# A change to a kernel

A Trainium2 kernel in raw Bass. Each change is traced through the code before it is run; then its result is given, and at the end why.

## The inputs

From the reference program:

~~~python
D_MODEL = 1024
BATCH = 1
SEQ = 256
DEPTH = 2
GRID_W = 64
CTX_LEN = 256
N_MIXERS = 4
DIFF_MIXER = 0
NA_MIXER = 1
GQA_MIXER = 2
CONV_MIXER = 3
HEAD_DIM = 64
ATTN_SCALE = HEAD_DIM ** -0.5
DIFF_HEADS = D_MODEL // (2 * HEAD_DIM)
NA_HEADS = D_MODEL // HEAD_DIM
NA_WR = 8
NA_WC = 16
NA_QC = 16
NA_KC = NA_QC + NA_WC
GQA_Q_HEADS = D_MODEL // HEAD_DIM
GQA_KV_HEADS = 4
GQA_GROUP = GQA_Q_HEADS // GQA_KV_HEADS
ROPE_THETA = 10000.0
Q_BLOCK = 128
CONV_WIDTH = 3
N_EXPERTS = 16
N_GROUPS = 4
GROUP_SIZE = N_EXPERTS // N_GROUPS
GROUP_SCORE_TOPK = 2
TOPK_GROUPS = 1
TOP_K = 2
EXPERT_FF = 512
NORM_EPS = 1e-6
NEG_INF = -1e30
kernel_name = 'hybrid_interleaved_diffusion_trunk_shared_router_moe'
_drawn_inputs = setup_inputs
def setup_inputs(seed: int = 0) -> dict:
    key = jax.random.key(seed)
    keys = iter(jax.random.split(key, 64))
    def nrm(shape, scale):
        return jax.random.normal(next(keys), shape, jnp.float32) * scale
    def gain(shape):
        return 1.0 + nrm(shape, 0.02)
    n_a, n_b, n_c, n_d = (len(range(m, DEPTH, N_MIXERS)) for m in range(N_MIXERS))
    d = D_MODEL
    fan = d ** -0.5
    return {
        'x': nrm((BATCH, SEQ, d), 1.0),
        'c': nrm((BATCH, d), 1.0),
        'ctx': nrm((BATCH, CTX_LEN, d), 1.0),
        'c_ctx': nrm((d,), 1.0),
        'ada_w': nrm((DEPTH, d, 6 * d), 0.5 * fan),
        'ada_b': nrm((DEPTH, 6 * d), 0.02),
        'norm1_g': gain((DEPTH, d)),
        'norm2_g': gain((DEPTH, d)),
        'final_norm_g': gain((d,)),
        'diff_w_qkv': nrm((n_a, d, 3 * d), fan),
        'diff_w_o': nrm((n_a, d, d), fan),
        'diff_lambda_q1': nrm((n_a, HEAD_DIM), 0.1),
        'diff_lambda_k1': nrm((n_a, HEAD_DIM), 0.1),
        'diff_lambda_q2': nrm((n_a, HEAD_DIM), 0.1),
        'diff_lambda_k2': nrm((n_a, HEAD_DIM), 0.1),
        'diff_subln_g': gain((n_a, 2 * HEAD_DIM)),
        'na_w_qkv': nrm((n_b, d, 3 * d), fan),
        'na_w_o': nrm((n_b, d, d), fan),
        'na_rpb': nrm((n_b, NA_HEADS, 2 * NA_WR - 1, 2 * NA_WC - 1), 0.1),
        'gqa_w_qkv': nrm((n_c, d, (GQA_Q_HEADS + 2 * GQA_KV_HEADS) * HEAD_DIM), fan),
        'gqa_w_o': nrm((n_c, GQA_Q_HEADS * HEAD_DIM, d), fan),
        'gqa_q_norm_g': gain((n_c, HEAD_DIM)),
        'gqa_k_norm_g': gain((n_c, HEAD_DIM)),
        'conv_w_in': nrm((n_d, d, 3 * d), fan),
        'conv_w': nrm((n_d, CONV_WIDTH, d), CONV_WIDTH ** -0.5),
        'conv_w_out': nrm((n_d, d, d), fan),
        'router_w': nrm((d, N_EXPERTS), fan),
        'router_bias': nrm((N_EXPERTS,), 0.01),
        'moe_w_gate': nrm((DEPTH, N_EXPERTS, d, EXPERT_FF), fan),
        'moe_w_up': nrm((DEPTH, N_EXPERTS, d, EXPERT_FF), fan),
        'moe_w_down': nrm((DEPTH, N_EXPERTS, EXPERT_FF, d), EXPERT_FF ** -0.5),
    }
def setup_inputs(seed=0):
    import zlib
    import numpy as np
    out = dict(_drawn_inputs(seed))
    spreads = {}
    factors = {'final_norm_g': 9.164, 'diff_subln_g': 3.757, 'na_rpb': 25.848}
    for name, (base, spread) in spreads.items():
        noise = np.random.default_rng([zlib.crc32(name.encode()), seed]).standard_normal(out[name].shape)
        drawn = base * np.exp(spread * noise) if base else spread * noise
        out[name] = jnp.asarray(drawn.astype(out[name].dtype))
    for name, factor in factors.items():
        out[name] = (out[name] * factor).astype(out[name].dtype)
    return out
~~~

## The kernel

This version passes the check below. Parts that the changes do not touch are left out, as marked.

~~~python
import math
from contextlib import ExitStack
import numpy as np
import concourse.bass as bass
from concourse import mybir
F32 = mybir.dt.float32
F32R = mybir.dt.float32r
I32 = mybir.dt.int32
ALU = mybir.AluOpType
ACT = mybir.ActivationFunctionType
X_AXIS = mybir.AxisListType.X
P = 128
D = 1024
KC = D // P
SEQ = 256
CTX = 256
LAYERS = 2
TILES = (SEQ + CTX) // P
CTX_TILES = CTX // P
GRID_W = 64
GRID_H = SEQ // GRID_W
HD = 64
SCALE = HD ** -0.5
EPS = 1e-6
DIFF_HEADS = D // (2 * HD)
NA_HEADS = D // HD
NA_WR, NA_WC = 8, 16
RPB_H, RPB_W = 2 * NA_WR - 1, 2 * NA_WC - 1
# ... lines 29 to 33 left out
STRIP = 512
NEG = 1e30
NO_ROW = 100000
SLOTS = 32
GROUPS = P // SLOTS
MAX_BLOCKS = N_EXP + (2 * (SEQ + CTX) - N_EXP) // SLOTS
BLK_COLS = MAX_BLOCKS + 3
# ... lines 41 to 43 left out
SET_KB = (0, 48, 96)
H_KB, R_KB, EXTRA_KB, ARENA_KB = 144, 160, 168, 184
EXTRA = 3
TILES_OF = [list(range(TILES)), list(range(CTX_TILES, TILES))]
# ... lines 48 to 57 left out
def constants():
    t = np.zeros((P, CONST_COLS), np.float32)
    def put(name, a):
        lo, hi = CONST_AT[name]
# ... lines 62 to 89 left out
def build_trunk(nc, x, c, ctx, c_ctx, ada_w, ada_b, norm1_g, norm2_g, final_norm_g, diff_w_qkv, diff_w_o,
# ... lines 91 to 93 left out
    with ExitStack() as stack:
        def sb(name, shape, dt=F32):
            return stack.enter_context(nc.sbuf_tensor(name, shape, dt))
        def sem(name):
            return stack.enter_context(nc.semaphore(name))
        def over(name, kb, shape, dt=F32):
            with ExitStack() as shared:
                if kb > 0:
                    shared.enter_context(nc.sbuf_tensor(f"below_{name}", [P, kb * 256], F32))
                return shared.enter_context(nc.sbuf_tensor(name, shape, dt))
        x_high = over("x_high", SET_KB[0], [P, KC, TILES * P], F32R)
        w_high = [over(f"w_high_{i}", SET_KB[0] + 16 + 8 * i, [P, KC // 2, STRIP], F32R) for i in range(3)]
        small_in = over("small_in", SET_KB[0] + 40, [P, D])
        mod_part = over("mod_part", SET_KB[0] + 46, [P, STRIP])
        tm_ctx = over("tm_ctx", SET_KB[0] + 40, [P, CTX_TILES, D])
        ada_late = over("ada_late", SET_KB[0], [P, 2, KC, STRIP])
        qT = over("qT", SET_KB[1], [P, KC, TILES * P])
        q_lat = over("q_lat", SET_KB[1], [P, KC, SEQ])
        tm_lat = over("tm_lat", SET_KB[1] + 8, [P, TILES - CTX_TILES, D])
        kT = over("kT", SET_KB[1] + 16, [P, KC, TILES * P])
        val = over("val", SET_KB[1] + 32, [P, TILES, D])
        ring = over("ring", SET_KB[2], [P, 3, KC, STRIP])
        w_low = over("w_low", SET_KB[2], [P, 3, KC, STRIP], F32R)
        ao = over("ao", SET_KB[2] + 32, [P, TILES, D])
# ... lines 118 to 123 stand in the diff
        expert_sets = over("expert_sets", 0, [P, 3, 3, KC * STRIP])
        extra = over("extra", EXTRA_KB, [P, 2, KC * STRIP])
        sb("arena", [P, 256 * ARENA_KB])
        resid = sb("resid", [P, TILES, D])
        cst = sb("cst", [P, CONST_COLS])
        vec = sb("vec", [P, N_VEC])
        adab = sb("adab", [P, LAYERS * 48])
# ... lines 131 to 136 left out
        subln = sb("subln", [P, 1])
        stat = sb("stat", [P, 4, 4 * DIFF_HEADS])
        att = sb("att", [P, 4, 8])
# ... lines 140 to 147 left out
        ps = stack.enter_context(nc.psum_tensor("ps", [P, 8, 512], F32))
        vec_rows = small_in[:, 0:P]
        adab_rows = small_in[:, P:2 * P]
        lam_in = small_in[:, 2 * P:2 * P + 4 * HD].rearrange("p (a b) -> p a b", b=HD)
        lam_products = small_in[:, 4 * P:4 * P + 2 * HD].rearrange("p (a b) -> p a b", b=HD)
# ... lines 153 to 156 left out
        def heads_out(l, t):
            return ao[:, t - TILES_OF[l][0]]
# ... lines 159 to 191 left out
        y_dram = [nc.dram_tensor(f"expert_rows_{l}", [2 * TILES * P, D], F32).ap() for l in range(LAYERS)]
        mod_dram = [nc.dram_tensor(f"mod_rows_{l}", [96, P], F32) for l in range(LAYERS)]
        def const(name, n=None):
            lo, hi = CONST_AT[name]
            return cst[:, lo:hi]
        ident = const("ident")
# ... lines 198 to 211 left out
        s_v = sem("vector_steps")
# ... lines 213 to 233 left out
        s_sc = [sem(f"scores_{l}") for l in range(LAYERS)]
        s_nm = [sem(f"maxima_{l}") for l in range(LAYERS)]
        s_ex = [sem(f"exps_{l}") for l in range(LAYERS)]
        s_pr = sem("diff_probs")
        s_pt = [sem(f"probs_turned_{l}") for l in range(LAYERS)]
        s_pc = [sem(f"probs_turned_copied_{l}") for l in range(LAYERS)]
        s_pv = [sem(f"attended_{l}") for l in range(LAYERS)]
        s_oe = [sem(f"attended_copied_{l}") for l in range(LAYERS)]
        s_on = sem("heads_normalised")
        s_hs = sem("head_squares")
# ... lines 244 to 249 stand in the diff
        s_hst = [sem(f"h2_stored_{l}") for l in range(LAYERS)]
        s_h2t = [sem(f"h2_turned_{l}") for l in range(LAYERS)]
        s_h2A = [sem(f"h2_turned_copied_act_{l}") for l in range(LAYERS)]
        s_lg = [sem(f"logits_{l}") for l in range(LAYERS)]
        s_lgs = sem("logits_scaled")
        s_le = [sem(f"logit_exps_{l}") for l in range(LAYERS)]
        s_ch = [sem(f"choices_{l}") for l in range(LAYERS)]
# ... lines 257 to 289 left out
        qkv_jobs, strips, at = [], [], []
# ... lines 291 to 330 left out
        def strip(l, j):
            return STRIP_AT[strips[l][j][4]]
# ... lines 333 to 348 left out
        def split_weights(eng, l, p, half):
# ... lines 350 to 354 left out
            if eng is nc.scalar:
# ... lines 356 to 361 left out
                eng.copy(high, strip(l, st)[:, ks]).then_inc(s_whi, 1)
# ... lines 363 to 366 left out
        def split_inputs(eng, l, s, half):
            ks, cols = slice(half * KC // 2, (half + 1) * KC // 2), slice(s * CTX, s * CTX + (CTX, SEQ)[s])
            number = sum(HALF_INPUTS[:l]) + 2 * s + half
            if eng is nc.scalar:
                for copied in (s_heA, s_heD):
                    eng.wait_ge(copied[l], s * KC // 2 + (half + 1) * KC // 4)
                eng.copy(x_high[:, ks, cols], hT[:, ks, cols]).then_inc(s_xhi, 1)
# ... lines 374 to 377 left out
        STREAM_BANKS = [(0, 1, 2, 3), (2, 3, 6, 7)]
        def stream_in(eng, l, s):
            for half in range(2):
                j = 2 * half + (eng is nc.vector)
                eng.wait_ge(s_ht[l][s], j + 1)
                for c in range(2):
                    k = 2 * j + c
                    src = ps[:, STREAM_BANKS[s][j], c * 2 * P:(c + 1) * 2 * P]
                    dst = hT[:, k, s * 2 * P:(s + 1) * 2 * P]
                    shift, scale = mod[:, l, k, s:s + 1], mod[:, l, KC + k, s:s + 1]
                    if eng is nc.scalar:
                        eng.activation(dst, src, ACT.Identity, bias=shift, scale=scale).then_inc(s_heA[l], 1)
                    else:
                        eng.tensor_scalar(dst, src, scale, shift, ALU.mult, ALU.add).then_inc(s_heD[l], 1)
                split_inputs(eng, l, s, half)
        qkv_copy, qk_index = [], []
        for l in range(LAYERS):
            n_act = n_dve = n_qk = 0
            copies, index = [], []
            for g, t in qkv_jobs[l]:
                if l == 0 and g < 4 and t >= CTX_TILES:
                    n_dve += 1
                    copies.append(("dve", s_qeD[l], n_dve))
                else:
                    n_act += 1
                    copies.append(("act", s_qeA[l], n_act))
                index.append(n_qk if g < 4 else None)
                n_qk += g < 4
            qkv_copy.append(copies)
# ... lines 407 to 413 stand in the diff
            return CTX_TILES if t < CTX_TILES else TILES
        NT = [len(t) for t in TILES_OF]
        HALF = D // 2
        def scaled(l, m):
            return sum(NT[:l]) + m + 1
        N_KEPT = [4, 2]
        def gate_set(p):
            return p if p < EXTRA else "extra" if p == EXTRA else (p - 1) % 3
        def nth_load(w, p):
            used = [q for q in range(N_EXP) if (q % 3 if w == 2 else gate_set(q)) == (p % 3 if w == 2 else gate_set(p))]
            return used.index(p) + 1, len(used)
# ... lines 425 to 428 left out
        def _(sp):
            def small(dst, src):
                sp.dma_start(dst, src).then_inc(s_small, 16)
# ... lines 432 to 438 left out
            def load_strip(l, j):
                src, g, _, _, slot = strips[l][j]
                last = before_in_slot(l, slot, j)
                if last is not None:
                    _, _, used, value, _ = strips[l][last]
                    sp.wait_ge(used, value)
# ... lines 445 to 448 left out
            sp.dma_start(resid[:, 0:CTX_TILES], ctx.rearrange("a (t p) d -> p (a t) d", p=P)).then_inc(s_x, 16)
            sp.dma_start(resid[:, CTX_TILES:TILES], x.rearrange("a (t p) d -> p (a t) d", p=P)).then_inc(s_x, 16)
            for j in range(2, ADA_QKV + 1):
                load_strip(0, j)
            for i, v in enumerate((diff_lambda_q1, diff_lambda_k1, diff_lambda_q2, diff_lambda_k2)):
                sp.dma_start(lam_in[:, i, :], v.broadcast_to([P, HD])).then_inc(s_late, 16)
            sp.dma_start(rbias[:], router_bias.partition_broadcast(P)).then_inc(s_late, 16)
            sp.dma_start(rw[:], router_w.rearrange("(k p) e -> p k e", p=P)).then_inc(s_late, 16)
            def load_rows(l, targets):
                for i, piece, s in targets:
                    src = bass.AP(mod_dram[l], (piece * KC * 2 + s) * P, [[0, P], [2 * P, KC], [1, P]])
                    sp.dma_start(rows[:, i].rearrange("p (k n) -> p k n", n=P), src).then_inc(s_rows, 16)
# ... lines 461 to 484 left out
            def later_parts(l, p, which, ws, back=3):
                e = expert_at(l, p)
                for w in ws:
                    if w != 1:
                        blocks = sp.value_load(plan[0:1, bass.ds(p + 1 - (3 if w == 2 else back), 1)], min_val=1, max_val=MAX_BLOCKS)
                        sp.wait_ge((m_gu, m_gu, m_dn)[w][l], blocks + (w == 2))
# ... lines 491 to 497 stand in the diff
                    sp.wait_ge(used[l], value)
                    expert_weights(l, w, 2, 2)
                if l == 0:
                    sp.wait_ge(s_we[0], 2 * NT[0])
                    load_rows(0, [(s, 5, s) for s in range(2)])
                sp.wait_ge(s_h[l], NT[l])
                extra_part(l, 0)
                sp.wait_ge(s_hst[l], 16 * NT[l])
                sp.wait_ge(s_lg[l], NT[l] + 1)
# ... lines 507 to 518 left out
            def load_expert_rows(l, pairs):
# ... lines 520 to 522 left out
                for m, t in enumerate(TILES_OF[l]):
                    if m >= 2:
                        sp.wait_ge(s_cb[l], m - 1)
                    for k in range(2):
                        src = y_dram[l][k * TILES * P + m * P:k * TILES * P + (m + 1) * P, :]
                        sp.dma_start(val[:, 2 * (m % 2) + k], src).then_inc(s_yl[l][m % 2], 16)
            for w, used, value in ((0, s_ada, 2 * ADA - 1), (1, s_ada, 2 * ADA), (2, s_adt, 2 * ADA)):
                sp.wait_ge(used, value)
# ... lines 531 to 541 left out
            sp.wait_ge(s_cb[0], NT[0])
            for par in range(2):
                for h in range(NA_HEADS):
                    src = bass.AP(na_rpb.tensor, h * RPB_H * RPB_W + (NA_WR - 1 - 2 - par) * RPB_W + NA_WC - GRID_W,
                                  [[1, GRID_W], [RPB_W, 6], [1, GRID_W]])
                    sp.dma_start(bias[par * GRID_W:(par + 1) * GRID_W, h], src).then_inc(s_bias, 16)
# ... lines 548 to 555 left out
            sp.wait_ge(s_nm[1], len(units[1]))
# ... lines 557 to 560 left out
            for m, t in enumerate(TILES_OF[1]):
                sp.wait_ge(s_fin, m + 1)
                sp.dma_start(out[0, m * P:(m + 1) * P, :], heads_out(1, t)).then_inc(s_out, 16)
            sp.wait_ge(s_out, 16 * NT[1])
        @block.gpsimd
        def _(pool):
# ... lines 567 to 569 left out
            def fill(dst, value):
                fills[0] += 1
                pool.memset(dst, value).then_inc(s_set, 1)
                pool.wait_ge(s_set, fills[0])
            fill(cond[:], 0.0)
            for l in range(LAYERS):
                pool.wait_ge(s_lg[l], NT[l] + 1)
# ... lines 577 to 590 left out
                pool.wait_ge(s_hst[l], 16 * NT[l])
# ... lines 592 to 638 left out
                if l == 0:
                    pool.wait_ge(s_small, 16 * VECTOR_LOADS)
                    pool.wait_ge(s_bias, 16 * 2 * NA_HEADS)
                    valid = const("valid").unsqueeze(1).to_broadcast([P, 6, GRID_W])
                    invalid = const("invalid").unsqueeze(1).to_broadcast([P, 6, GRID_W])
                    for h in range(NA_HEADS):
                        pool.tensor_tensor(bias[:, h], bias[:, h], valid, ALU.mult).then_inc(s_bias_done, 1)
                    for h in range(NA_HEADS):
                        pool.wait_ge(s_bias_done, NA_HEADS)
                        pool.tensor_tensor(bias[:, h], bias[:, h], invalid, ALU.add).then_inc(s_bias_done, 1)
        @block.scalar
        def _(act):
            def square_rows(t, src, dst):
                act.activation(dst, src, ACT.Square, accum_out=stat[:, 0, t:t + 1]).then_inc(s_sq, 1)
# ... lines 653 to 656 left out
            def copy_mod(a):
# ... lines 658 to 660 left out
                act.copy(mod_part[:], ps[:, mod_banks(a)[0]]).then_inc(s_adc, 1)
# ... lines 662 to 665 left out
            def weigh_first(l, m):
                act.wait_ge(s_yl[l][m % 2], 32 * (m // 2 + 1))
                y1 = val[:, 2 * (m % 2)]
                act.activation(y1, y1, ACT.Copy, scale=wts[:, 0, m:m + 1]).then_inc(s_w1[l], 1)
# ... lines 670 to 676 left out
            for l in range(LAYERS):
# ... lines 678 to 681 left out
                if l == 0:
# ... lines 683 to 685 left out
                    act.activation(lam[:, 2:4], lam[:, 0:2], ACT.Exp).then_inc(s_lam_exp, 1)
# ... lines 687 to 692 left out
                def copy_turned(m, g, t):
                    act.wait_ge(s_qt[l], m + 1)
                    src = ps[:, 4 + m % 2].rearrange("p (k t) -> p k t", t=P)
                    kk = slice(4 * (g % 2), 4 * (g % 2) + 4)
                    if g >= 2:
                        act.copy(kT[:, kk, t * P:(t + 1) * P], src).then_inc(s_qc[l], 1)
                        return
                    q_to, t0 = (qT, t) if l == 0 else (q_lat, t - CTX_TILES)
                    act.copy(q_to[:, kk, t0 * P:(t0 + 1) * P], src).then_inc(s_qc[l], 1)
                last = None
                for n, (g, t) in enumerate(qkv_jobs[l]):
# ... lines 704 to 710 left out
                    if qkv_copy[l][n][0] == "act":
                        m = qk_index[l][n]
                        act.wait_ge(s_qm[l], n + 1)
                        if m is None:
                            dst = val[:, t, (g - 4) * STRIP:(g - 3) * STRIP]
                        else:
                            if m >= 2:
                                act.wait_ge(s_qt[l], m - 1)
                            dst = tm(l, 0)[:, (m % 2) * STRIP:(m % 2 + 1) * STRIP]
                        act.activation(dst, ps[:, n % 2], ACT.Copy,
                                       scale=SCALE if g < 2 else 1.0).then_inc(s_qeA[l], 1)
# ... lines 722 to 728 left out
                if l == 0:
                    def exps(u):
                        t, h = units[0][u]
                        nk = key_tiles(t) * P
                        act.wait_ge(s_nm[0], u + 1)
                        if u >= 3:
                            act.wait_ge(s_pt[0], u - 2)
                        for cc in range(2):
                            act.activation(hT[:, 2 * (u % 3) + cc, 0:nk], ps[:, 2 * (u % 2) + cc, 0:nk], ACT.Exp,
                                           bias=att[:, u % 3, cc:cc + 1],
                                           accum_out=att[:, u % 3, 4 + cc:5 + cc]).then_inc(s_ex[0], 1)
                    def copy_probs(u):
                        t, h = units[0][u]
                        nk = key_tiles(t) * P
                        act.wait_ge(s_pt[0], u + 1)
                        if u >= 2:
                            act.wait_ge(s_pv[0], u - 1)
                        act.copy(hT[:, 6 + u % 2, 0:nk], ps[:, (4, 7)[u % 2], 0:nk]).then_inc(s_pc[0], 1)
                    def copy_out(u):
                        t, h = units[0][u]
                        act.wait_ge(s_pv[0], u + 1)
                        act.activation(ps[:, 5, 2 * HD:4 * HD], ps[:, 5, 0:2 * HD], ACT.Square,
                                       accum_out=stat[:, 0, 8 * t + h:8 * t + h + 1]).then_inc(s_hs, 1)
                        act.copy(heads_out(0, t)[:, h * 2 * HD:(h + 1) * 2 * HD], ps[:, 5, 0:2 * HD]).then_inc(s_oe[0], 1)
                    U = len(units[0])
                    for u in range(U + 3):
                        if u < U:
                            exps(u)
                        if u % ATT_STEP == 0 and u // ATT_STEP < 2 * ADA - ADA_ATT:
                            copy_mod(ADA_ATT + u // ATT_STEP)
                        if 2 <= u < U + 2:
                            copy_probs(u - 2)
                        if u >= 3:
                            copy_out(u - 3)
                    act.wait_ge(s_ms, norm_step("sub"))
# ... lines 764 to 784 stand in the diff
                        act.wait_ge(s_lam, 3)
                    for hf in range(2):
# ... lines 787 to 796 stand in the diff
                    if hf == 1:
                        act.wait_ge(s_sq, squares(f"2 of {l}") + 2 * m)
                    act.activation(ps[:, 7], resid[:, t, hf * HALF:(hf + 1) * HALF], ACT.Square,
                                   accum_out=stat[:, 0, 8 * hf + t:8 * hf + t + 1]).then_inc(s_sq, 1)
                def copy_turned_row(m, hf):
                    act.wait_ge(s_h2t[l], 2 * m + hf + 1)
                    if l == 0 and m == NT[0] - 1 and hf == 0:
                        act.wait_ge(s_hst[0], 16 * (NT[0] - 2))
                    act.copy(turned_row(l, m)[:, 4 * hf:4 * hf + 4],
                             ps[:, 2 + hf].rearrange("p (k t) -> p k t", t=P)).then_inc(s_h2A[l], 1)
                def finish_row(m):
                    t = TILES_OF[l][m]
                    square_half(m, 1)
                    copy_turned_row(m, 1)
                    act.wait_ge(s_ms, norm_step(f"2 of {l}") + m)
                    act.activation(stat[:, 2, t:t + 1], stat[:, 1, t:t + 1], ACT.Sqrt).then_inc(s_rt, 1)
# ... lines 813 to 821 stand in the diff
                    square_half(m, 0)
                    copy_turned_row(m, 0)
                    if m >= 1:
                        store_h(m - 1)
                finish_row(NT[l] - 1)
                act.wait_ge(s_lgs, scaled(l, NT[l] - 1))
                act.activation(rt[:, 0, 0:NT[l] * N_EXP], logit_rows[:, 0:NT[l] * N_EXP], ACT.Exp, scale=-1.0).then_inc(s_le[l], 1)
                store_h(NT[l] - 1)
                def keep(m):
                    act.copy(kept(l, m), resid[:, TILES_OF[l][m]]).then_inc(s_keep, 1)
# ... lines 832 to 834 left out
                for m in range(2, NT[l]):
                    keep(m)
                pairs = act.value_load(plan[0:1, N_EXP + 1:N_EXP + 2], min_val=N_EXP // 2, max_val=(MAX_BLOCKS + 1) // 2)
                def copy_block_out(b):
                    act.copy(blk_out[b], ps[:, 5, 0:DG]).then_inc(m_y[l], 1)
                gate = ps[:, 0, 0:FG]
                with act.Fori(0, pairs) as j:
                    act.activation(att[:, 0, 3:4], att[:, 0, 0:1], ACT.Silu)
# ... lines 843 to 863 left out
            for m, t in enumerate(TILES_OF[1]):
                act.wait_ge(s_cb[1], m + 1)
                act.activation(heads_out(1, t), resid[:, t], ACT.Square, accum_out=stat[:, 0, t:t + 1]).then_inc(s_sq, 1)
# ... lines 867 to 869 left out
        def _(dve):
            steps = [0]
            def step(ins):
                steps[0] += 1
                ins.then_inc(s_v, 1)
                dve.wait_ge(s_v, steps[0])
# ... lines 876 to 879 left out
            tt, ts, stt = dve.tensor_tensor, dve.tensor_scalar, dve.scalar_tensor_tensor
# ... lines 881 to 891 left out
            def modulation(l, first, last):
                cols = slice(first * KC, last * KC)
# ... lines 894 to 906 left out
            def norm1(l, t):
# ... lines 908 to 911 left out
                ts(tm(l, t), resid[:, t], stat[:, 3, t:t + 1], None, ALU.mult).then_inc(s_xn[l], 1)
# ... lines 913 to 921 left out
            def router_weights(l):
                dve.wait_ge(s_ada, 2 * ADA)
                for s in range(l, 2):
                    shift, scale = (mod[:, l, piece * KC:(piece + 1) * KC, s].unsqueeze(2).to_broadcast([P, KC, N_EXP]) for piece in (3, 4))
# ... lines 926 to 929 left out
            for l in range(LAYERS):
# ... lines 931 to 955 left out
                for n, (g, t) in enumerate(qkv_jobs[l]):
# ... lines 957 to 973 left out
                    lo = CONST_AT["cos"][0] + 32 * (t - CTX_TILES)
                    cos = cst[:, lo:lo + 32].unsqueeze(1).to_broadcast([P, 16, 32])
                    lo = CONST_AT["sin"][0] + 32 * (t - CTX_TILES)
                    sin = cst[:, lo:lo + 32].unsqueeze(1).to_broadcast([P, 16, 32])
                    src = ps[:, n % 2].rearrange("p (a b) -> p a b", b=32)
                    by_cos = tm(l, 1)[:, 0:STRIP].rearrange("p (a b) -> p a b", b=32)
                    by_sin = tm(l, 1)[:, STRIP:2 * STRIP].rearrange("p (a b) -> p a b", b=32)
                    scale = SCALE if g < 2 else 1.0
# ... lines 982 to 985 left out
                    dst = tm(l, 0)[:, (m % 2) * STRIP:(m % 2 + 1) * STRIP].rearrange("p (a b) -> p a b", b=32)
                    step(tt(dst[:, 0::2], by_cos[:, 0::2], by_sin[:, 1::2], ALU.subtract))
                    sync(tt(dst[:, 1::2], by_cos[:, 1::2], by_sin[:, 0::2], ALU.add), s_qeD[l])
                if l == 0:
                    sum_mod(ADA_ATT - 1)
                    def maxima(u):
                        t, h = units[0][u]
                        nk = key_tiles(t) * P
                        dve.wait_ge(s_sc[0], u + 1)
                        if u >= 3:
                            dve.wait_ge(s_ex[0], 2 * (u - 2))
                        dve.tensor_reduce(att[:, u % 3, 0:2], ps[:, 2 * (u % 2):2 * (u % 2) + 2, 0:nk], X_AXIS, ALU.max,
                                          negate=True).then_inc(s_nm[0], 1)
                    def probs(u):
# ... lines 1000 to 1002 left out
                        dve.wait_ge(s_ex[0], 2 * u + 2)
                        step(dve.reciprocal(a[:, 6:8], a[:, 4:6]))
                        p0, p1 = hT[:, 2 * (u % 3), 0:nk], hT[:, 2 * (u % 3) + 1, 0:nk]
                        step(ts(p1, p1, a[:, 7:8], lam[:, 5:6], ALU.mult, ALU.mult))
                        stt(p0, p0, a[:, 6:7], p1, ALU.mult, ALU.add).then_inc(s_pr, 1)
                    U = len(units[0])
                    for u in range(U + 1):
                        if u < U:
# ... lines 1011 to 1019 left out
                        if u == U - 4:
                            router_weights(0)
                    dve.wait_ge(s_hs, U)
                    dve.wait_ge(s_oe[0], U)
                    sync(mean_square(stat[:, 1], stat[:, 0], 2 * HD), s_ms)
                    dve.wait_ge(s_rt, norm_step("sub"))
                    step(dve.reciprocal(stat[:, 3], stat[:, 2]))
                    def normalise_heads(m):
                        o = heads_out(0, m).rearrange("p (h d) -> p h d", d=2 * HD)
                        r = stat[:, 3, 8 * m:8 * m + 8].unsqueeze(2).to_broadcast([P, DIFF_HEADS, 2 * HD])
                        tt(o, o, r, ALU.mult).then_inc(s_on, 1)
# ... lines 1031 to 1056 stand in the diff
                if l == 0:
                    dve.wait_ge(s_rows, 16 * 6)
                else:
                    dve.wait_ge(s_rows, 16 * (8 + 4))
                def add_out(m, hf):
                    t = TILES_OF[l][m]
                    j = 2 * m + hf
                    cols = slice(hf * HALF, (hf + 1) * HALF)
                    dve.wait_ge(s_wm[l], j + 1)
                    step(tt(ps[:, j % 2], ps[:, j % 2], row(l, 0, t)[:, cols], ALU.mult))
                    sync(tt(resid[:, t, cols], resid[:, t, cols], ps[:, j % 2], ALU.add), s_we[l])
                    step(tt(heads_out(l, t)[:, cols], resid[:, t, cols], row(l, 2, t)[:, cols], ALU.mult))
                def finish_row(m):
                    t = TILES_OF[l][m]
# ... lines 1071 to 1075 left out
                    step(dve.reciprocal(stat[:, 3, t:t + 1], stat[:, 2, t:t + 1]))
                    stt(heads_out(l, t), heads_out(l, t), stat[:, 3, t:t + 1], row(l, 1, t), ALU.mult, ALU.add).then_inc(s_h[l], 1)
                    dve.wait_ge(s_lg[l], m + 2)
                    cols = slice(m * N_EXP, (m + 1) * N_EXP)
                    stt(logit_rows[:, cols], ps[:, 6, cols], stat[:, 3, t:t + 1], logit_shift[:, int(t >= CTX_TILES)],
# ... lines 1081 to 1168 left out
                tt(oh_slot[:, 0:Q], slot, rt[:, 13, 0:Q].unsqueeze(2).to_broadcast([P, Q, SLOTS]), ALU.is_equal).then_inc(s_oh[l], 1)
# ... lines 1170 to 1173 left out
                tt(here, here, dest.unsqueeze(3).to_broadcast([P, 2, nt, BLK_COLS]), ALU.mult).then_inc(s_oh[l], 1)
# ... lines 1175 to 1237 left out
        def _(pe):
            def turn(dst, src, rows_n=P):
                return pe.transpose(dst, src, ident[0:rows_n, 0:rows_n])
# ... lines 1241 to 1265 left out
            def modulation_rows(l):
                pe.wait_ge(s_mod, l + 2)
                turn(ps[0:96, 6, 0:P], mod[:, l].rearrange("p j s -> p (j s)")).then_inc(s_modT, 1)
# ... lines 1269 to 1271 left out
            for l in range(LAYERS):
                def turn_stream(s):
                    pe.wait_ge(s_xn[l], CTX_TILES * (s + 1))
# ... lines 1275 to 1279 left out
                    for j, bank in enumerate(STREAM_BANKS[s]):
                        for c in range(2):
                            for t in range(2):
                                mm = turn(ps[:, bank, (2 * c + t) * P:(2 * c + t + 1) * P],
                                          tm(l, 2 * s + t)[:, (2 * j + c) * P:(2 * j + c + 1) * P])
                        mm.then_inc(s_ht[l][s], 1)
                def turn_qk(n):
                    m = qk_index[l][n]
                    _, copied, value = qkv_copy[l][n]
                    pe.wait_ge(copied, value)
# ... lines 1290 to 1292 left out
                    for k in range(4):
                        mm = (turn_mirrored if mirrored else turn)(ps[:, 4 + m % 2, k * P:(k + 1) * P],
                                  tm(l, 0)[:, (m % 2) * STRIP + k * P:(m % 2) * STRIP + (k + 1) * P])
                    mm.then_inc(s_qt[l], 1)
                for n, (g, t) in enumerate(qkv_jobs[l]):
# ... lines 1298 to 1305 left out
                    if n >= 2:
                        kind, copied, value = qkv_copy[l][n - 2]
                        pe.wait_ge(copied, value)
                    pos, job, is_last = qkv_pos[l][n]
                    half_strip = HALF_STRIPS * l + 2 * pos
                    for k in range(KC):
                        half = k // (KC // 2)
                        if k % (KC // 2) == 0:
                            if pos == 0:
                                pe.wait_ge(s_xlo, sum(HALF_INPUTS[:l]) + 2 * (t // CTX_TILES) + half + 1)
# ... lines 1316 to 1320 left out
                        for i, (x_part, w_part) in enumerate(((x_high, high), (x_high, low), (x_low, high))):
                            mm = pe.matmul(ps[:, n % 2], x_part[:, k, tok], w_part, start=(k == 0 and i == 0),
                                           stop=(k == KC - 1 and i == 2))
                        if k == KC // 2 - 1 and is_last:
                            mm.then_inc(s_half, 1)
                    mm.then_inc(s_qm[l], 1)
# ... lines 1327 to 1342 left out
                for _, copied, value in qkv_copy[l][-2:]:
                    pe.wait_ge(copied, value)
                if l == 0:
                    def scores(u):
                        t, h = units[0][u]
                        nk = key_tiles(t) * P
                        if u >= 2:
                            pe.wait_ge(s_ex[0], 2 * (u - 1))
                        for cc in range(2):
                            dims = slice(cc * HD, (cc + 1) * HD)
                            mm = pe.matmul(ps[:, 2 * (u % 2) + cc, 0:nk], qT[dims, h, t * P:(t + 1) * P],
                                           kT[dims, h, 0:nk], start=True, stop=True)
                        mm.then_inc(s_sc[0], 1)
                    def turn_probs(u):
                        t, h = units[0][u]
                        pe.wait_ge(s_pr, u + 1)
                        if u >= 2:
                            pe.wait_ge(s_pc[0], u - 1)
                        for k in range(key_tiles(t)):
                            mm = turn(ps[:, (4, 7)[u % 2], k * P:(k + 1) * P], hT[:, 2 * (u % 3), k * P:(k + 1) * P])
                        mm.then_inc(s_pt[0], 1)
                    def attend(u):
                        t, h = units[0][u]
                        nk = key_tiles(t)
                        pe.wait_ge(s_pc[0], u + 1)
                        if u >= 1:
                            pe.wait_ge(s_oe[0], u)
                        for k in range(nk):
                            mm = pe.matmul(ps[:, 5, 0:2 * HD], hT[:, 6 + u % 2, k * P:(k + 1) * P],
                                           val[:, k, h * 2 * HD:(h + 1) * 2 * HD], start=(k == 0), stop=(k == nk - 1))
                        mm.then_inc(s_pv[0], 1)
                    U = len(units[0])
                    for u in range(U + 3):
                        if u < U:
# ... lines 1377 to 1379 left out
                        if 2 <= u < U + 2:
# ... lines 1381 to 1388 left out
                else:
                    def scores1(pair):
                        if pair >= 4:
                            pe.wait_ge(s_ex[1], pair - 2)
                        for u in (pair, pair + 1):
                            t, h = units[1][u]
                            dims = slice(h % 2 * HD, (h % 2 + 1) * HD)
                            pe.matmul(ps[:, u % 4], q_lat[dims, h // 2, (t - CTX_TILES) * P:(t - CTX_TILES + 1) * P], kT[dims, h // 2, :],
                                      start=True, stop=True).then_inc(s_sc[1], 1)
                    def turn_probs1(u):
                        pe.wait_ge(s_ex[1], u + 1)
# ... lines 1400 to 1436 stand in the diff
                    for hf in range(2):
                        j = 2 * m + hf
                        if j >= 2:
                            pe.wait_ge(s_we[l], j - 1)
# ... lines 1441 to 1449 stand in the diff
                            if hf == 0 and m >= 1 and k == 1:
                                turn_row(m - 1, 1)
                            if hf == 0 and m >= 1 and k == KC - 2:
                                logits(m - 1, 1)
                            if hf == 1 and k == KC // 2:
                                turn_row(m, 0)
                def turn_row(m, hf):
                    t = TILES_OF[l][m]
                    pe.wait_ge(s_we[l], 2 * m + hf + 1)
                    if m >= 1:
                        pe.wait_ge(s_h2A[l], 2 * (m - 1) + hf + 1)
                    for k in range(4):
                        mm = turn(ps[:, 2 + hf, k * P:(k + 1) * P], resid[:, t, (4 * hf + k) * P:(4 * hf + k + 1) * P])
                    mm.then_inc(s_h2t[l], 1)
                def logits(m, hf):
                    t = TILES_OF[l][m]
                    pe.wait_ge(s_h2A[l], 2 * m + hf + 1)
                    for k in range(4 * hf, 4 * hf + 4):
                        mm = pe.matmul(ps[:, 6, m * N_EXP:(m + 1) * N_EXP], turned_row(l, m)[:, k, :],
# ... lines 1469 to 1475 stand in the diff
                pe.wait_ge(s_mod, 4 + l)
                one = const("block")[:, 1:2].to_broadcast([P, P])
                for s in range(l, 2):
# ... lines 1479 to 1492 stand in the diff
                both = rt[:, 10:12, :].rearrange("p i w -> p (i w)")
                pe.matmul(ps[:, 4, 0:w + N_EXP], const("before"), both[:, 0:w + N_EXP], start=True, stop=False)
                for j in range(nt):
                    later = both[:, j * N_EXP:(j + 1) * N_EXP].unsqueeze(1).to_broadcast([P, nt - j, N_EXP])
                    mm = pe.matmul(ps[:, 4, (j + 1) * N_EXP:w + N_EXP].rearrange("p (a b) -> p a b", b=N_EXP), ones, later,
                                   start=False, stop=(j == nt - 1))
                mm.then_inc(s_rk[l], 1)
                pe.wait_ge(s_oh[l], 2)
                for q in range(2 * nt):
                    for g in range(GROUPS):
                        mm = pe.matmul(ps[g * SLOTS:(g + 1) * SLOTS, 4, P:P + BLK_COLS], oh_slot[:, q], oh_blk[:, q],
                                       start=(q == 0), stop=(q == 2 * nt - 1), skip_group_check=True)
                mm.then_inc(s_tab[l], 1)
                def block_products(bank, n_out, lhs_T, n_chunks, weights):
                    for k in range(n_chunks):
                        for g in range(GROUPS):
                            mm = pe.matmul(ps[g * SLOTS:(g + 1) * SLOTS, bank, 0:n_out], lhs_T[:, k, :], weights(k, g),
                                           start=(k == 0), stop=(k == n_chunks - 1), skip_group_check=True)
                    return mm
# ... lines 1512 to 1587 left out
~~~

## The check

Each version is built for the chip and then run in the instruction-level simulator with its race detector on. The run must end, and the outputs must be finite and agree with the reference within bounds. A version can fail by a data race, a semaphore race, a deadlock, NaN or inf, wrong values, a read of memory that it has not written, or a refusal by the build. The simulator fills memory that was never written with NaN and refuses most reads of bytes that still belong to an earlier tile.

## Change 1, to the kernel above

~~~diff
--- before.py
+++ after.py
@@ -118,6 +118,9 @@
         hT = over("hT", H_KB, [P, KC, TILES * P])
         x_low = over("x_low", H_KB, [P, KC, TILES * P], F32R)
         moe = over("moe", H_KB, [P, KC * TILES * P])
+        o_lat = over("o_lat", H_KB, [P, KC, SEQ])
+        prob = over("prob", H_KB + 8, [P, 4, TILES * P])
+        prob_T = over("prob_T", SET_KB[2] + 32, [P, 2, 2, TILES, SEQ])
         tm_all = over("tm_all", R_KB, [P, TILES, D])
         rows = over("rows", R_KB, [P, 6, D])
         bias = over("bias", R_KB, [P, NA_HEADS, 6, GRID_W])
@@ -244,6 +247,7 @@
         s_w1 = [sem(f"first_experts_weighed_{l}") for l in range(LAYERS)]
         s_ot = [sem(f"o_turned_{l}") for l in range(LAYERS)]
         s_oc = [sem(f"o_turned_copied_{l}") for l in range(LAYERS)]
+        s_rc = sem("sums_inverted")
         s_wm = [sem(f"wo_products_{l}") for l in range(LAYERS)]
         s_we = [sem(f"wo_added_{l}") for l in range(LAYERS)]
         s_h = [sem(f"h2_ready_{l}") for l in range(LAYERS)]
@@ -407,7 +411,12 @@
             qk_index.append(index)
         N_QK = [sum(i is not None for i in qk_index[l]) for l in range(LAYERS)]
         units = [[(t, h) for t in TILES_OF[0] for h in range(DIFF_HEADS)],
-                 [(t, h) for t in TILES_OF[1] for h in range(NA_HEADS)]]
+                 [(t, 2 * g + c) for g in range(NA_HEADS // 2) for t in TILES_OF[1] for c in range(2)]]
+        HEAD_PAIRS = NA_HEADS // 2
+        def row_sums(u):
+            return att[:, u % 4:u % 4 + 2, 4 * (u // 4 % 2) + 2:4 * (u // 4 % 2) + 3]
+        def inverse_sums(u, n=1):
+            return att[:, u % 4:u % 4 + n, 4 * (u // 4 % 2) + 3:4 * (u // 4 % 2) + 4]
         def mod_banks(a):
             return (6, 7) if a < ADA_ATT else (6, 6)
         def key_tiles(t):
@@ -491,7 +500,7 @@
                         sp.sem_inc(s_turn_sp, 1)
                     expert_weights(l, w, e, which[w == 2])
             def load_experts(l):
-                for w, used, value in ((0, s_sc, len(units[l])), (1, s_sc, len(units[l])), (2, s_pv, len(units[l]))):
+                for w, used, value in ((0, s_sc, len(units[l])), (1, s_sc, len(units[l])), (2, s_pv, (len(units[0]), HEAD_PAIRS)[l])):
                     sp.wait_ge(used[l], value)
                     expert_weights(l, w, 1, 1)
                 for w, used, value in ((0, s_wm, 2 * NT[l] - 1), (1, s_wm, 2 * NT[l])):
@@ -764,21 +773,23 @@
                     act.activation(stat[:, 2], stat[:, 1], ACT.Sqrt).then_inc(s_rt, 1)
                 else:
                     def copy_probs1(u):
+                        t, h = units[1][u]
                         act.wait_ge(s_pt[1], u + 1)
-                        if u >= 2:
-                            act.wait_ge(s_pv[1], u - 1)
-                        act.copy(hT[:, 4 + u % 2], ps[:, (4, 7)[u % 2]]).then_inc(s_pc[1], 1)
+                        if u >= 8:
+                            act.wait_ge(s_pv[1], u // 4 - 1)
+                        cols = slice((t - CTX_TILES) * P, (t - CTX_TILES + 1) * P)
+                        act.copy(prob_T[:, u // 4 % 2, h % 2, :, cols],
+                                 ps[:, (4, 7)[u % 2]].rearrange("p (k q) -> p k q", q=P)).then_inc(s_pc[1], 1)
                     U = len(units[1])
-                    for u, (t, h) in enumerate(units[1]):
-                        act.wait_ge(s_nm[1], u + 1)
-                        if u >= 4:
-                            act.wait_ge(s_pt[1], u - 3)
-                        act.activation(hT[:, u % 4], ps[:, u % 4], ACT.Exp, bias=att[:, u % 4, 0:1],
-                                       accum_out=att[:, u % 4, 2:3]).then_inc(s_ex[1], 1)
+                    for u in range(U + 2):
+                        if u < U:
+                            act.wait_ge(s_nm[1], u + 1)
+                            if u >= 4:
+                                act.wait_ge(s_pt[1], u - 3)
+                            act.activation(prob[:, u % 4], ps[:, u % 4], ACT.Exp, bias=att[:, u % 4, 4 * (u // 4 % 2):4 * (u // 4 % 2) + 1],
+                                           accum_out=att[:, u % 4, 4 * (u // 4 % 2) + 2:4 * (u // 4 % 2) + 3]).then_inc(s_ex[1], 1)
                         if u >= 2:
                             copy_probs1(u - 2)
-                    copy_probs1(U - 2)
-                    copy_probs1(U - 1)
                 def turned_out(m):
                     t = TILES_OF[l][m]
                     if l == 0 and m == 0:
@@ -787,10 +798,7 @@
                         act.wait_ge(s_ot[l], 2 * m + hf + 1)
                         dst = hT[:, 4 * hf:4 * hf + 4, t * P:(t + 1) * P]
                         src = ps[:, 4 + hf].rearrange("p (k t) -> p k t", t=P)
-                        if l == 0:
-                            act.activation(dst, src, ACT.Copy, scale=subln[:, 0:1]).then_inc(s_oc[l], 1)
-                        else:
-                            act.copy(dst, src).then_inc(s_oc[l], 1)
+                        act.activation(dst, src, ACT.Copy, scale=subln[:, 0:1]).then_inc(s_oc[l], 1)
                 def square_half(m, hf):
                     t = TILES_OF[l][m]
                     act.wait_ge(s_we[l], 2 * m + hf + 1)
@@ -813,9 +821,10 @@
                 def store_h(m):
                     act.wait_ge(s_h[l], m + 1)
                     act.dma_start(h_dram[l][m * P:(m + 1) * P, :], heads_out(l, TILES_OF[l][m])).then_inc(s_hst[l], 16)
-                turned_out(0)
+                if l == 0:
+                    turned_out(0)
                 for m in range(NT[l]):
-                    if m + 1 < NT[l]:
+                    if l == 0 and m + 1 < NT[l]:
                         turned_out(m + 1)
                     if m >= 1:
                         finish_row(m - 1)
@@ -1031,26 +1040,32 @@
                     normalise_heads(0)
                 else:
                     dve.wait_ge(s_bias_done, 2 * NA_HEADS)
-                    def scale_out(u):
-                        t, h = units[1][u]
-                        dve.wait_ge(s_ex[1], u + 1)
-                        step(dve.reciprocal(att[:, u % 4, 3:4], att[:, u % 4, 2:3]))
-                        dve.wait_ge(s_pv[1], u + 1)
-                        ts(heads_out(1, t)[:, h * HD:(h + 1) * HD], ps[:, 5 + u % 2, 0:HD], att[:, u % 4, 3:4], None,
-                           ALU.mult).then_inc(s_oe[1], 1)
-                    for u, (t, h) in enumerate(units[1]):
-                        a = att[:, u % 4]
-                        lo = 2 - 2 * (t - CTX_TILES)
-                        dve.wait_ge(s_sc[1], u + 1)
-                        loc = ps[:, u % 4, CTX:CTX + SEQ]
-                        step(tt(loc, loc, bias[:, h, lo:lo + GRID_H].rearrange("p r c -> p (r c)"), ALU.add))
-                        dve.tensor_reduce(a[:, 0:1], ps[:, u % 4], X_AXIS, ALU.max, negate=True).then_inc(s_nm[1], 1)
-                        if u >= 3:
-                            scale_out(u - 3)
+                    def invert_sums(u):
+                        dve.wait_ge(s_ex[1], u + 2)
+                        dve.reciprocal(inverse_sums(u, 2), row_sums(u)).then_inc(s_rc, 1)
+                    def scale_out(g):
+                        dve.wait_ge(s_pv[1], g + 1)
+                        in_order = o_lat[:, g].rearrange("p (b q) -> p b q", q=GRID_W)[:, :, ::-1]
+                        o, r = (ps[:, 5 + g % 2, i * SEQ:(i + 1) * SEQ].rearrange("p (b q) -> p b q", q=GRID_W) for i in range(2))
+                        step(dve.tensor_copy(in_order, r))
+                        tt(in_order, o, in_order, ALU.mult).then_inc(s_oe[1], 1)
+                    U = len(units[1])
+                    for u in range(U + 8):
+                        if u < U:
+                            t, h = units[1][u]
+                            lo = 2 - 2 * (t - CTX_TILES)
+                            dve.wait_ge(s_sc[1], u + 1)
+                            loc = ps[:, u % 4, CTX:CTX + SEQ]
+                            step(tt(loc, loc, bias[:, h, lo:lo + GRID_H].rearrange("p r c -> p (r c)"), ALU.add))
+                            dve.tensor_reduce(att[:, u % 4, 4 * (u // 4 % 2):4 * (u // 4 % 2) + 1], ps[:, u % 4], X_AXIS, ALU.max,
+                                              negate=True).then_inc(s_nm[1], 1)
+                        if u % 2 == 1 and 3 <= u < U + 3:
+                            invert_sums(u - 3)
+                        if u % 4 == 0 and u >= 8:
+                            scale_out(u // 4 - 2)
                         if u == 8:
                             router_weights(1)
-                    for u in range(len(units[1]) - 3, len(units[1])):
-                        scale_out(u)
+                    scale_out(HEAD_PAIRS - 1)
                 if l == 0:
                     for m in range(1, TILES):
                         normalise_heads(m)
@@ -1400,37 +1415,40 @@
                         if u >= 2:
                             pe.wait_ge(s_pc[1], u - 1)
                         for k in range(TILES):
-                            mm = turn(ps[:, (4, 7)[u % 2], k * P:(k + 1) * P], hT[:, u % 4, k * P:(k + 1) * P])
+                            mm = turn(ps[:, (4, 7)[u % 2], k * P:(k + 1) * P], prob[:, u % 4, k * P:(k + 1) * P])
                         mm.then_inc(s_pt[1], 1)
-                    def attend1(u):
-                        t, h = units[1][u]
-                        pe.wait_ge(s_pc[1], u + 1)
-                        if u >= 2:
-                            pe.wait_ge(s_oe[1], u - 1)
+                    def attend1(g):
+                        if g >= 2:
+                            pe.wait_ge(s_oe[1], g - 1)
+                        pe.wait_ge(s_rc, 2 * g + 2)
+                        for u in range(4 * g, 4 * g + 4):
+                            t, h = units[1][u]
+                            pe.matmul(ps[h % 2 * HD:(h % 2 + 1) * HD, 5 + g % 2, SEQ + (t - CTX_TILES) * P:SEQ + (t - CTX_TILES + 1) * P],
+                                      inverse_sums(u).rearrange("p a b -> p (a b)").to_broadcast([P, HD]), ident, start=True, stop=True,
+                                      skip_group_check=True)
+                        pe.wait_ge(s_pc[1], 4 * g + 4)
                         for k in range(TILES):
-                            mm = pe.matmul(ps[:, 5 + u % 2, 0:HD], hT[:, 4 + u % 2, k * P:(k + 1) * P],
-                                           val[:, k, h * HD:(h + 1) * HD], start=(k == 0), stop=(k == TILES - 1))
+                            for c in range(2):
+                                h = 2 * g + c
+                                mm = pe.matmul(ps[c * HD:(c + 1) * HD, 5 + g % 2, 0:SEQ], val[:, k, h * HD:(h + 1) * HD],
+                                               prob_T[:, g % 2, c, k], start=(k == 0), stop=(k == TILES - 1), skip_group_check=True)
                         mm.then_inc(s_pv[1], 1)
                     U = len(units[1])
-                    for u in range(U + 3):
+                    for u in range(U + 4):
                         if u < U and u % 2 == 0:
                             scores1(u)
                         if 2 <= u < U + 2:
                             turn_probs1(u - 2)
-                        if u >= 3:
-                            attend1(u - 3)
+                        if u % 4 == 3 and u >= 7:
+                            attend1(u // 4 - 1)
                 def turn_out(m):
                     t = TILES_OF[l][m]
-                    if l == 0:
-                        pe.wait_ge(s_on, m + 1)
-                    elif m == 0:
-                        pe.wait_ge(s_oe[1], len(units[1]))
+                    pe.wait_ge(s_on, m + 1)
                     for hf in range(2):
                         if m >= 1:
                             pe.wait_ge(s_oc[l], 2 * (m - 1) + hf + 1)
                         for k in range(4):
-                            mm = (turn_mirrored if l == 1 else turn)(
-                                ps[:, 4 + hf, k * P:(k + 1) * P], heads_out(l, t)[:, (4 * hf + k) * P:(4 * hf + k + 1) * P])
+                            mm = turn(ps[:, 4 + hf, k * P:(k + 1) * P], heads_out(l, t)[:, (4 * hf + k) * P:(4 * hf + k + 1) * P])
                         mm.then_inc(s_ot[l], 1)
                 def project_out(m):
                     t = TILES_OF[l][m]
@@ -1441,9 +1459,10 @@
                         if m == 0:
                             wait_strip(pe, l, at[l]["wo", hf])
                         for k in range(KC):
-                            if hf == 0 and k % (KC // 2) == 0:
-                                pe.wait_ge(s_oc[l], 2 * m + k // (KC // 2) + 1)
-                            mm = pe.matmul(ps[:, j % 2], hT[:, k, t * P:(t + 1) * P], strip(l, at[l]["wo", hf])[:, k, :],
+                            if l == 0 and hf == 0 and k % (KC // 2) == 0:
+                                pe.wait_ge(s_oc[0], 2 * m + k // (KC // 2) + 1)
+                            heads_T = hT[:, k, t * P:(t + 1) * P] if l == 0 else o_lat[:, k, m * P:(m + 1) * P]
+                            mm = pe.matmul(ps[:, j % 2], heads_T, strip(l, at[l]["wo", hf])[:, k, :],
                                            start=(k == 0), stop=(k == KC - 1))
                             if k == KC - 1:
                                 mm.then_inc(s_wm[l], 1)
@@ -1469,7 +1488,10 @@
                                        router_w2[:, int(t >= CTX_TILES), k, :], start=(k == 0), stop=(k == KC - 1))
                     if hf == 1:
                         mm.then_inc(s_lg[l], 1)
-                turn_out(0)
+                if l == 0:
+                    turn_out(0)
+                else:
+                    pe.wait_ge(s_oe[1], HEAD_PAIRS)
                 if l == 0:
                     pe.wait_ge(s_late, 16 * LATE_LOADS)
                     pe.wait_ge(s_modR, 2)
@@ -1479,14 +1501,13 @@
                     mm = pe.matmul(ps[:, 6, (TILES + s) * N_EXP:(TILES + s + 1) * N_EXP], one, logit_shift[:, s], start=True, stop=True)
                 mm.then_inc(s_lg[l], 1)
                 for m in range(NT[l]):
-                    if m + 1 < NT[l]:
+                    if l == 0 and m + 1 < NT[l]:
                         turn_out(m + 1)
                     project_out(m)
                     logits(m, 0)
                 turn_row(NT[l] - 1, 1)
                 logits(NT[l] - 1, 1)
                 pe.wait_ge(s_set, l + 2)
-                pe.wait_ge(s_oc[l], 2 * NT[l])
                 pe.wait_ge(s_ch[l], 1)
                 nt = NT[l]
                 w = nt * N_EXP
~~~

### Trace

1. Hunks in order.
- `o_lat`, `prob`, `prob_T`: new views of the arena at 144, 152 and 128 KB.
- `s_rc`: new semaphore.
- `units[1]`: reordered by head pair; helpers `row_sums`, `inverse_sums` on `att`.
- `load_experts`: `s_pv[1]` target becomes `HEAD_PAIRS`.
- ACT: `copy_probs1` writes `prob_T`; exps write `prob`; loop runs to `U + 2`; `turned_out` becomes layer 0 only.
- DVE: `invert_sums`, `scale_out(g)` into `o_lat`, loop to `U + 8`, plus a trailing `scale_out`.
- PE: `attend1(g)` into banks 5 and 6, loop to `U + 4`; `turn_out` becomes layer 0 only; `project_out` reads `o_lat` in layer 1; the `s_oc` wait before the ranking matmuls goes.

2. Views. `o_lat` is 8*256*4 = 8 KB, 144 to 152. `prob` is 4*512*4 = 8 KB, 152 to 160. `prob_T` is 2*2*4*256*4 = 16 KB, 128 to 144, over `ao` and ring slot 2. No space is added. Does `prob_T` meet a live weight strip? The first copy waits on `s_pt[1]`, whose turns follow the layer's qkv matmuls on PE. The `wo` strips are released by `s_wm` to set 2, w = 0 and 1, that is 96 to 128 KB. `ao` is next written in `add_out` after `s_wm[1]`, behind every `attend1`. This closes. The place of `turned_row(1, m)` is in left-out lines, so nothing is concluded about it.

3. Units. u = 4g + 2(t index) + c, h = 2g + c, so 8*2*2 = 32 units. For g = 0: (2,0), (2,1), (3,0), (3,1). `u // 4` is g and `u % 2` is `h % 2`. `scores1(pair)` still takes two heads on partition halves 0:64 and 64:128 into two banks; pair 4 waits `s_ex[1] >= 2`, so banks 0 and 1 have been read. Closed.

4. `att` slots. Units u and u + 8 share a slot and column. Could the sum of unit 8 overwrite that of unit 0 before its reciprocal? `attend1(0)`, at PE trip 7, waits `s_rc >= 2`; `scores1(8)` follows on PE, then `s_sc`, DVE, `s_nm`, ACT. The exp of unit 8 is therefore behind the inversion. The inverse column is likewise rewritten only behind `attend1(0)`. Closed.

5. Inverses. `invert_sums(u)` waits `s_ex[1] >= u + 2`, covering both sums. It runs at odd trips 3 to 33: sixteen increments, and `attend1(7)` waits for 16. The matmul of a broadcast `[P, 64]` stationary column against `ident` gives 1/sum of query q in every output row, at columns 256 onward of the bank. Writer and shape agree.

6. PSUM groups in `attend1`. The four inverse matmuls each stand alone with `start=True`. The later `start=True` at k = 0 clears bits, not data, by the Trainium skill's PSUM page, so the inverses survive. The two heads write partitions 0:64 and 64:128, disjoint quadrants, so their accumulation groups do not clear each other. Closed. In `scale_out` the copy reads one PSUM input; the multiply reads one PSUM and one SBUF input, which that page permits.

7. Progress. ACT's copy of unit 8 waits `s_pv[1] >= 1`; `attend1(0)` is issued at PE trip 7 and needs `s_pc >= 4`, given by ACT's trip 5. DVE trip 8 waits `s_sc >= 9`, and `scores1(8)` follows `attend1(0)` on PE. `attend1(2)` at trip 15 waits `s_oe >= 1`, given at DVE trip 8. At the end, `attend1(7)` at trip 35 needs `s_rc >= 16` (DVE trip 33), `s_pc >= 32`, and `s_oe >= 6` (DVE trip 28). No cycle is found.

8. Removed waits. `pe.wait_ge(s_oc[l], 2 * NT[l])` guarded bank 4. In layer 0, `project_out(3)` still waits `s_oc[0]` for 7 and then 8. In layer 1 bank 4 holds turned probabilities, and `attend1(7)` waits `s_pc >= 32`. Its loss is harmless.

9. How often does `scale_out` run? The condition is `if u % 4 == 0 and u >= 8: scale_out(u // 4 - 2)` in `for u in range(U + 8)`, u = 0 to 39. Trips 8, 12, 16, 20, 24, 28, 32, 36 give g = 0, 1, 2, 3, 4, 5, 6, 7. After the loop stands `scale_out(HEAD_PAIRS - 1)`, which is `scale_out(7)` again. Pair 7 is scaled twice, and `s_oe[1]` gets nine increments, not eight.

10. Is the second call ordered against PE? Its own wait, `dve.wait_ge(s_pv[1], 8)`, is already met. It again executes `step(dve.tensor_copy(in_order, r))`, reading bank 5 + 7 % 2 = 6 and writing `o_lat[:, 7]`, and then the multiply, which reads bank 6 and rewrites `o_lat[:, 7]`. PE waits `pe.wait_ge(s_oe[1], HEAD_PAIRS)`, that is 8, reached by the trip-36 call. The ninth increment is awaited by no printed line.

11. What PE does after value 8. Its next wait, `pe.wait_ge(s_mod, 4 + l)`, could perhaps order the two. Its apparent producer, `router_weights(1)`, runs at DVE trip 8, before either call, so it gives no order after the second. PE then writes `ps[:, 6, (TILES + s) * N_EXP:...]` with the `one` matmul: bank 6, all quadrants, while the second `scale_out(7)` reads bank 6. The PSUM page names a TensorE write and a VectorE access to one bank and quadrant at once as a collision, and nothing here separates them.

12. The SBUF side. `project_out(0)` reads `o_lat[:, k, m * P:(m + 1) * P]`, and at k = 7 reads the bytes being rewritten. Between the second copy and multiply they hold bare reciprocals, so the rewrite is not harmless even though its final value is the same. DVE's later `s_wm[1]` wait in `add_out` comes after the duplicate call and does not hold PE back.

13. Weighing. Slot reuse, counts, accumulation groups and progress close. The duplicated `scale_out(7)` occurs on every build, and both its conflicts, bank 6 and `o_lat[:, 7]`, lack an ordering edge. The negative-step view in `scale_out` and the unseen `turned_row` are lesser doubts. The forecast is a data race between DVE's second `scale_out(7)` and PE's start of the layer-1 output projection.

Verdict before the run: it fails with a data race (chance of passing: 5 in 100).

### Result

The version failed with a data race.

~~~text
RaceCondition: Single-core race (core 0)
WRITE(o_lat) without proper synchronization with prior op WRITE(o_lat) which is DVE instruction #620, but this WRITE is only synchronized with DVE instructions through #619.
Prior Instruction I-3503 : DVE TensorTensor wait:S[vector_steps]>=243 out=[dt.float32@o_lat_set+1855:[[2048, 128], [64, 4], [-1, 64]]] in=[dt.float32@ps_set+3072:[[4096, 128], [1, 256]], dt.float32@o_lat_set+1855:[[2048, 128], [64, 4], [-1, 64]]] op=AluOpType.mult  update:S[attended_copied_1]++1
Current Instruction I-3505 : DVE TensorCopy wait:S[attended_1]>=8 out=[dt.float32@o_lat_set+1855:[[2048, 128], [64, 4], [-1, 64]]] in=[dt.float32@ps_set+3328:[[4096, 128], [1, 256]]]  update:S[vector_steps]++1
~~~

## Trying a fix

Step 9 found it. I-3503 is the multiply of trip 36's `scale_out(7)`, I-3505 the trailing call's copy: offset 1855 = 7*256 + 63 is `o_lat[:, 7]`, 3072 and 3328 bank 6. Each pair needs one call; bounding the loop leaves the trailing one.

~~~diff
--- before.py
+++ after.py
@@ -1051,5 +1051,5 @@
                         tt(in_order, o, in_order, ALU.mult).then_inc(s_oe[1], 1)
                     U = len(units[1])
-                    for u in range(U + 8):
+                    for u in range(U + 4):
                         if u < U:
                             t, h = units[1][u]
~~~

Trips 0 to 35 keep all 32 maxima and the sixteen inversions, the last at trip 33. The scaling trips 8 to 32 give pairs 0 to 6, and the trailing call gives pair 7 once. So `s_oe[1]` ends at 8, after the last multiply, before PE writes bank 6 or reads `o_lat`. No wait loses its producer. The remaining risk is in later code that the race hid, such as the unseen `turned_row`; it weighs little. Chance of passing: 90 in 100.

The patched version passed the check.

The run confirms that one call of `scale_out` per pair removes the reported race; the patched version was not run on a chip. The patch cures the fault: eight calls remain, and `s_oe[1]` ends at 8. It gives up nothing, since trips 36 to 39 did no work but the pair's first scaling, which the trailing call now does. By the code, keeping the longer loop and dropping the trailing call after it would also leave eight.

## Why change 1 failed

The rule that decides the case comes from the message: program order on DVE alone does not order two writes to the same bytes. The multiply in `scale_out` increments only `s_oe[1]` and is not wrapped in `step`, and the wait of a repeated call, for `s_pv[1]`, is already met.

Before the change the loop scaled units 0 to 28 and the tail 29 to 31, each once and into its own columns.

The reported pair alone is unclear on a chip: the second call recomputes the same values if its copy lands after the first call's multiply. The duplicate as a whole can do harm: PE passes `pe.wait_ge(s_oe[1], HEAD_PAIRS)` after the eighth increment and may write the bank while DVE rereads it, which the Trainium skill's PSUM page calls a collision (not run).

The trace in hindsight. Step 9 decided it: eight calls in the loop plus one, with nine `s_oe[1]` increments, recounts correctly. The trace found the faulty line but missed the reported pair. Step 13 is false in "a data race between DVE's second `scale_out(7)` and PE's": the message names two DVE writes, the first call's multiply and the second call's copy. Its "both its conflicts" omits that third one, and step 10 looked only at PE.

Step 2's placing of the `wo` strips and step 11's "apparent producer" of `s_mod` rest on left-out lines. The PE conflicts of steps 11 and 12 were never reported by a run; the patched version lacks them, having no second call. Its pass shows no checker objection to the `prob_T` overlay or the negative-step view, both unchanged there.

To carry over. When a loop is lengthened to drain a pipeline, list which indices its delayed call reaches before keeping a tail call after it, and check whether a wait, directly or through another engine, orders a repeated call behind the last write of the bytes that it rewrites.
